# A change to a kernel

A Trainium2 kernel in raw Bass. Each change is traced through the code before it is run; then its result is given, and at the end why.

## The inputs

From the reference program:

~~~python
D_MODEL = 1024
BATCH = 1
SEQ = 1024
DEPTH = 1
DEC_BATCH = 8
DEC_SEQ = 8
PAST_LEN = 2048
PAGE_SIZE = 128
N_HEADS = 8
NOPE_DIM = 64
ROPE_DIM = 32
V_HEAD = 64
Q_LORA = 384
KV_LORA = 256
ATTN_WIDTH = N_HEADS * V_HEAD
CONV_CH = 512
CONV_K = 31
IN_WIDTH = Q_LORA + KV_LORA + ROPE_DIM + 2 * CONV_CH
MIX_WIDTH = ATTN_WIDTH + CONV_CH
D_FF = ((8 * D_MODEL // 3 + 255) // 256) * 256
PLE_DIM = 256
ROPE_THETA = 10000.0
Q_BLOCK = 128
EPS = 1e-6
NEG_INF = -1e30
SCALE = 1.0 / math.sqrt(NOPE_DIM + ROPE_DIM)
kernel_name = "hymba_conformer_mla_decoder_step"
F32 = jnp.float32
_drawn_inputs = setup_inputs
def setup_inputs(seed: int = 0) -> dict:
    key = jax.random.key(seed)
    ks = iter(jax.random.split(key, 48))
    def nrm(shape, scale=1.0):
        return jax.random.normal(next(ks), shape, F32) * scale
    def gain(n):
        return 1.0 + nrm((DEPTH, n), 0.05)
    n_pages = PAST_LEN // PAGE_SIZE
    n_used = DEC_BATCH * n_pages
    n_pool = n_used + n_used // 4
    page_table = jax.random.permutation(next(ks), n_pool)[:n_used].reshape(DEC_BATCH, n_pages).astype(jnp.int32)
    return {
        "x_prompt": nrm((BATCH, SEQ, D_MODEL)),
        "x_sample": nrm((DEC_BATCH, DEC_SEQ, D_MODEL)),
        "cache_ckv": nrm((DEPTH, n_pool, PAGE_SIZE, KV_LORA)),
        "cache_kpe": nrm((DEPTH, n_pool, PAGE_SIZE, ROPE_DIM)),
        "state_conv": nrm((DEPTH, DEC_BATCH, CONV_K - 1, CONV_CH), 0.5),
        "page_table": page_table,
        "p_prompt": nrm((DEPTH, BATCH, SEQ, PLE_DIM)),
        "p_sample": nrm((DEPTH, DEC_BATCH, DEC_SEQ, PLE_DIM)),
        "norm_mix": gain(D_MODEL),
        "w_in": nrm((DEPTH, D_MODEL, IN_WIDTH), D_MODEL ** -0.5),
        "q_lora_norm": gain(Q_LORA),
        "w_uq": nrm((DEPTH, Q_LORA, N_HEADS * (NOPE_DIM + ROPE_DIM)), Q_LORA ** -0.5),
        "kv_norm": gain(KV_LORA),
        "w_uk": nrm((DEPTH, KV_LORA, N_HEADS * NOPE_DIM), KV_LORA ** -0.5),
        "w_uv": nrm((DEPTH, KV_LORA, N_HEADS * V_HEAD), KV_LORA ** -0.5),
        "q_nope_norm": gain(NOPE_DIM),
        "k_nope_norm": gain(NOPE_DIM),
        "q_pe_norm": gain(ROPE_DIM),
        "k_pe_norm": gain(ROPE_DIM),
        "conv_w": nrm((DEPTH, CONV_K, CONV_CH), CONV_K ** -0.5),
        "conv_b": nrm((DEPTH, CONV_CH), 0.02),
        "conv_ln_g": gain(CONV_CH),
        "conv_ln_b": nrm((DEPTH, CONV_CH), 0.02),
        "norm_out_attn": gain(ATTN_WIDTH),
        "norm_out_conv": gain(CONV_CH),
        "w_out": nrm((DEPTH, MIX_WIDTH, D_MODEL), MIX_WIDTH ** -0.5),
        "norm_ffn": gain(D_MODEL),
        "w_gate": nrm((DEPTH, D_MODEL, D_FF), D_MODEL ** -0.5),
        "w_up": nrm((DEPTH, D_MODEL, D_FF), D_MODEL ** -0.5),
        "w_down": nrm((DEPTH, D_FF, D_MODEL), D_FF ** -0.5),
        "norm_ple": gain(D_MODEL),
        "w_ple_gate": nrm((DEPTH, D_MODEL, D_MODEL), D_MODEL ** -0.5),
        "w_ple_proj": nrm((DEPTH, PLE_DIM, D_MODEL), PLE_DIM ** -0.5),
    }
def setup_inputs(seed=0):
    import zlib
    import numpy as np
    out = dict(_drawn_inputs(seed))
    spreads = {}
    factors = {'q_pe_norm': 6.385,
     'conv_ln_b': 5.203,
     'norm_ple': 8.0,
     'q_nope_norm': 4.556,
     'k_nope_norm': 3.422}
    for name, (base, spread) in spreads.items():
        noise = np.random.default_rng([zlib.crc32(name.encode()), seed]).standard_normal(out[name].shape)
        drawn = base * np.exp(spread * noise) if base else spread * noise
        out[name] = __import__('jax').numpy.asarray(drawn.astype(out[name].dtype))
    for name, factor in factors.items():
        out[name] = (out[name] * factor).astype(out[name].dtype)
    return out
~~~

## The kernel

This version passes the check below. Parts that the changes do not touch are left out, as marked.

~~~python
from contextlib import ExitStack, contextmanager
import numpy as np
import concourse.bass as bass
from concourse import mybir
P = 128
DM = 1024
SEQ = 1024
NSEQ, TQ = 8, 8
NS = NSEQ * TQ
PAST, PAGE = 2048, 128
NPAGE = PAST // PAGE
NH, DN, DR, DV = 8, 64, 32, 64
# ... lines 13 to 23 left out
NT = TILES + 1
NTOK = SEQ + NS
KC = DM // P
# ... lines 27 to 60 left out
KH = KC // 2
GATE_LOADS = 64
# ... lines 63 to 104 left out
COLS = {}
for _n, _k in (("norm_out_attn", 4), ("norm_out_conv", 4), ("norm_ffn", 8),
               ("norm_ple", 8), ("conv_b", 4)):
    COLS[_n] = (sum(k for _, k in COLS.values()), _k)
NCOL = sum(k for _, k in COLS.values())
# ... lines 110 to 118 left out
        before = self.n
# ... lines 120 to 124 left out
def build(nc, A, O):
    ctx = ExitStack()
    with ctx:
# ... lines 128 to 132 left out
        ident = sb("ident", [P, P])
        mhalf = sb("mhalf", [P, 4 * NH])
        gcol = sb("gcol", [P, NCOL])
# ... lines 136 to 249 left out
        at = R.at
# ... lines 251 to 271 left out
        at = R.at
# ... lines 273 to 297 left out
        q_bd = R.take(NSEQ, 4, NS)
# ... lines 299 to 305 left out
        kpeT = R.take(P)
# ... lines 307 to 311 left out
        m_part = R.take(NS)
        m_three = R.take(NS)
        m_row = R.take(P)
# ... lines 315 to 366 left out
        F = {}
# ... lines 368 to 391 left out
        B_full = {"B11": F["B11"][0], "B21": F["B21"][0], "B22": F["B22"][0], "T1": F["B11"][0], "T2": T2_full, "T3": F["B12"][0], "T4": F["B21"][0]}
# ... lines 393 to 395 left out
        B_lo = {"B11": window("B11_lo", shared_end + N2, (KH, TH), F32R), "B21": window("B21_lo", shared_end + 3 * N2, (KH, TH), F32R),
                "B22": F["B22"][1], "T1": F["B11"][1], "T2": T2_lo, "T3": F["B12"][1], "T4": F["B21"][1]}
        A_hi, A_lo = {}, {}
        for name, at in (("S3", NT * DM), ("A22", NT * DM + DM), ("A11", s_low_end), ("A12", s_low_end + DM), ("S4", s_low_end + 2 * DM),
                         ("S2", s_low_end + 3 * DM), ("S1", s_low_end + 4 * DM)):
# ... lines 401 to 404 left out
        s2t = window("s2t", raw_at + 4 * DM, (KH, P), F32)
        assert raw_at + 4 * DM + KH * P <= shared_end
        s3t = window("s3t", shared_end + 4 * N2, (KH, P), F32)
        assert shared_end + 4 * N2 + KH * P <= b_keep_end
        act_at = h_end + 3 * N2
        act_v = [window("act0", act_at, (NTOK,), F32), act1_late]
        U2 = [window("U2_0", act_at + NTOK, (TH,), F32), window("U2_1", u2_1_at, (TH,), F32)]
        assert act_at + NTOK + TH <= arena_cols
        V5 = v5_late
        A_raw = [{"A11": w[:, 0, 0:KH], "A12": w[:, 0, KH:KC], "A21": w[:, 1, 0:KH], "A22": w[:, 1, KH:KC]} for w in w_raw]
        A_from = [{"A11": r["A11"], "A12": r["A12"], "A22": r["A22"], "S1": r["A21"], "S2": s2t, "S3": s3t, "S4": r["A12"]} for r in A_raw]
        slot_at = [shared_end + i * N2 for i in range(4)] + [h_end + 2 * N2, h_end + N2]
        dn_raw = [window(f"dn_raw{i}", at, (2, HALF), F32) for i, at in enumerate(slot_at)]
        dn_lo_r = [window(f"dn_lo{i}", at, (2, HALF), F32R) for i, at in enumerate(slot_at)]
        dn_hi = [split_at(f"dn_hi{i}", at + 2 * HALF, 2, HALF) for i, at in enumerate(slot_at)]
        as_raw = [window("as_raw0", raw_at, (KT, NS), F32), window("as_raw1", b_keep_end + 3 * N2, (KT, NS), F32)]
        as_r = [as_split0.rearrange("p (k c) -> p k c", c=P), window("as_split1", b_keep_end + 3 * N2 + KT * NS, (KT, P), F32R)]
        wt = x2[:, 0:2, :]
# ... lines 423 to 432 left out
        w_pg = [window(f"w_pg{i}", at, (KC // 2, DM), F32) for i, at in enumerate(pg_at)]
        w_pg_lo_r = [window(f"w_pg_lo{i}", at, (KC // 2, DM), F32R) for i, at in enumerate(pg_at)]
# ... lines 435 to 447 left out
        ps = ctx.enter_context(nc.psum_tensor("ps", [P, 8, 512], F32))
        S = {}
        def s_(name):
            if name not in S:
                S[name] = sem(name)
            return S[name]
# ... lines 454 to 495 left out
        def W_COLS(b):
            return slice(QC, CW) if b % 2 == 0 else slice(0, CW - QC)
        def Q_COLS(b):
            return slice(CW - QC, CW) if b % 2 == 0 else slice(0, QC)
        def OUT_COLS(b):
            n, q = NH // 2 * DN, QC
            return (slice(0, n), slice(n, n + q)) if b % 2 == 0 else (slice(q, n + q), slice(0, q))
        K0, PT_BANK, PE_BANK, O_BANK = 0, 4, 6, 7
        KPE_AT = CW - QC
        def KPE_BANK(b, q):
            return K0 + 3 if 4 * b + q < 4 * NSEQ - 1 else K0 + 1
        def QKV(i, n):
            return n if i == 0 else 3 * i - 1 + n
        def rows_of(t):
            return P if t < TILES else NS
# ... lines 511 to 513 left out
        def nt_dve_mean(dve, stage, n, rows, col):
            dve.wait_ge(s_(stage + "_sumsq"), n)
            nc.vector.tensor_scalar(st(col + 1)[0:rows], st(col)[0:rows], 1.0 / DM, EPS, ALU.mult,
                                    ALU.add).then_inc(s_(stage + "_ms"), 1)
# ... lines 518 to 525 left out
        def nt_pe(pe, stage, n, rows, src, bank):
            pe.wait_ge(s_(stage + "_xn"), n)
            for k in range(KC):
                last = nc.tensor.transpose(ps[:, bank + k // 4, (k % 4) * P:(k % 4) * P + rows],
                                           src[0:rows, k * P:(k + 1) * P], ident[0:rows, 0:rows])
            last.then_inc(s_(stage + "_xT"), 1)
        def nt_dve_gain(dve, stage, n, rows, bank, gain, out):
            dve.wait_ge(s_(stage + "_xT"), n)
            g0 = COLS[gain][0] if isinstance(gain, str) else gain
# ... lines 535 to 546 left out
        def FIRST_A(n, name):
            return 1 + FIRST_LEFT.index((n, name))
# ... lines 549 to 552 left out
        def h_pieces(i):
            at, r = i * P, rows_of(OUT_TILES[i])
            cut = min(max(TH - at, 0), r)
            return [(th, at + r0 - th * TH, r0, r1) for th, r0, r1 in ((0, 0, cut), (1, cut, r)) if r1 > r0]
# ... lines 557 to 807 left out
        def _(pool):
# ... lines 809 to 852 left out
            def k_rope(i):
# ... lines 854 to 858 left out
                nc.gpsimd.tensor_copy(kh[0:r, :, DN:DQ], kr[0:r, t, :].unsqueeze(1).to_broadcast([r, NH, DR])).then_inc(s_("khr_ready"), 1)
# ... lines 860 to 869 left out
            for i in range(4):
                pool.wait_ge(s_("w_high"), W_HIGH(f"wl{i}"))
                k = slice(2 * i, 2 * i + 2)
                nc.gpsimd.tensor_tensor(wl_lo_r[:, k, :], wl_raw[:, k, :], wl_hi[:, k, :], ALU.subtract).then_inc(s_("w_low_pool"), 1)
# ... lines 874 to 900 left out
            nc.gpsimd.tensor_copy(ident_r, ident[:, :]).then_inc(s_("self_place"), 1)
# ... lines 902 to 906 left out
            def low_qk(c, p):
# ... lines 908 to 916 left out
                nc.gpsimd.tensor_tensor(v, raw.rearrange("p t n -> p (t n)"), hi[0:DQ, :], ALU.subtract).then_inc(s_("qk_low"), 1)
# ... lines 918 to 926 left out
            def low_q(b):
                pool.wait_ge(s_("w_high"), W_HIGH(f"cq{b}"))
                nc.gpsimd.tensor_tensor(cq(cw_lo_r, b), q_of(b), cq(cw_hi, b), ALU.subtract).then_inc(s_("w_low_pool"), 1)
            pool.wait_ge(s_("w_high"), W_HIGH("cw"))
            nc.gpsimd.tensor_tensor(cw_lo_r[:, :, :, QC:CW - QC], w_uk[:, :, :].rearrange("p k (a n) -> p k a n", a=2), cw_hi[:, :, :, QC:CW - QC], ALU.subtract)
# ... lines 932 to 935 left out
            nc.gpsimd.memset(q_bd, 0.0).then_inc(s_("self_place"), 1)
            nc.gpsimd.tensor_tensor(ident2, ident[:, 0:NS], ident[:, NS:2 * NS], ALU.add).then_inc(s_("self_place"), 1)
            def ln_pool(n, rows):
                pool.wait_ge(s_("var_ready"), n)
                nc.gpsimd.tensor_tensor(st(6)[0:rows], st(7)[0:rows], mhalf[0:rows, 0:1], ALU.pow).then_inc(s_("rstd_ln"), 1)
            def mix_pool(n, rows):
                pool.wait_ge(s_("msm_ready"), n)
                nc.gpsimd.tensor_tensor(st(22, 2)[0:rows], st(20, 2)[0:rows], mhalf[0:rows, 0:2], ALU.pow).then_inc(s_("rstd_m"), 1)
            def weight_sum(name, s):
                r = A_raw[s]
                out, a, b, op = {"S3": (s3t, r["A11"], r["A21"], ALU.subtract), "S1": (r["A21"], r["A21"], r["A22"], ALU.add),
                                 "S2": (s2t, r["A21"], r["A11"], ALU.subtract), "S4": (r["A12"], r["A12"], s2t, ALU.subtract)}[name]
                nc.gpsimd.tensor_tensor(out, a, b, op).then_inc(s_("s_sums"), 1)
            def weight_sums(n, loads, s, before):
                pool.wait_ge(s_(f"gate_loaded{s}"), GATE_LOADS + loads)
                if before is not None:
                    pool.wait_ge(s_("a_split"), before)
                weight_sum("S3", s)
                weight_sum("S1", s)
                pool.wait_ge(s_("s_sums"), 4 * n + 2)
                weight_sum("S2", s)
            def last_sum(n, s, ready):
                pool.wait_ge(s_("s_sums"), 4 * n + 3)
                pool.wait_ge(s_("a_split"), ready)
                weight_sum("S4", s)
            for b in range(NSEQ):
                for q, (g0, g1) in enumerate(STAT_PAGES):
                    pool.wait_ge(s_("msk_ready"), NSTAT * b + q + 1)
                    nc.gpsimd.tensor_tensor(rstd_k[:, g0:g1, :], ms_k[:, g0:g1, :],
                                            mhalf[:, 0:(g1 - g0) * NH].rearrange("p (g h) -> p g h", h=NH), ALU.pow).then_inc(s_("rstdk_ready"), 1)
# ... lines 966 to 973 left out
            for j in range(1, NT):
                if j + 1 < NT:
                    ln_pool(j + 2, rows_of(OUT_TILES[j + 1]))
                    mix_pool(j + 2, rows_of(OUT_TILES[j + 1]))
                if j == NT - 1:
                    pool.wait_ge(s_("m_xn"), NT)
                    pool.wait_ge(s_("c_wout_done"), NT - 1)
                    weight_sums(0, 32, 0, None)
                nt_pool(pool, "c", j, P, 0)
            last_sum(0, 0, FIRST_A(0, "A12"))
            nt_pool(pool, "c", NT, NS, 0)
            pool.wait_ge(s_("b_dve"), 1 + B_DVE.index("low T3B"))
            weight_sums(1, 32, 1, FIRST_A(0, "S3"))
            last_sum(1, 1, FIRST_A(1, "A12"))
            with pool.Fori(1, GROUPS) as g:
                for s in range(2):
                    weight_sums(2 * g + s, 32 * g + 32, s, 2 * NP * g + (NP * (s - 1) + 1 + PRODUCTS.index("P7")))
                    last_sum(2 * g + s, s, 2 * NP * g + (NP * s + 1 + PRODUCTS.index("P2")))
            def low_pg(i, k):
                nc.gpsimd.tensor_tensor(w_pg_lo_r[i][:, k, :], w_pg[i][:, k, :], w_pg_hi[i][:, k, :], ALU.subtract).then_inc(s_("w_low_pool"), 1)
            def low_pp(k):
                nc.gpsimd.tensor_tensor(w_pp_lo_r[:, k, :], w_pp[:, k, :], w_pp_hi[:, k, :], ALU.subtract).then_inc(s_("w_low_pool"), 1)
# ... lines 996 to 1003 left out
            for j, t in enumerate(PLE_TILES):
                nt_pool(pool, "c", NT + j + 1, rows_of(t), 0)
        @block.scalar
        def _(act):
# ... lines 1008 to 1015 left out
            def high_x(t):
# ... lines 1017 to 1019 left out
                nc.scalar.activation(hA_hi_r[:, :, t * P:t * P + r], src, ACT.Copy).then_inc(s_("act_high"), 1)
            def high_gw(c, u=slice(0, 2)):
# ... lines 1022 to 1026 left out
                nc.scalar.activation(gw_hi_r[c % 2][:, :, u, :], gw_raw[c % 2][:, :, u, :], ACT.Copy).then_inc(s_("w_high"), 1)
# ... lines 1028 to 1033 left out
            def high_wl(i):
                act.wait_ge(s_("wl_loaded"), 16)
                k = slice(2 * i, 2 * i + 2)
                nc.scalar.activation(wl_hi_r[:, k, :], wl_raw[:, k, :], ACT.Copy).then_inc(s_("w_high"), 1)
# ... lines 1038 to 1116 left out
            nc.scalar.activation(gout[0:NS, 1, :], ps[0:NS, GOUT_BANK + 1, :], ACT.Copy).then_inc(s_("gout_ready"), 1)
            for t in range(1, NT):
# ... lines 1119 to 1125 left out
                if t == 3:
                    act.wait_ge(s_("wq_loaded"), 16)
                    nc.scalar.activation(wq_hi_r, wq_raw, ACT.Copy).then_inc(s_("w_high"), 1)
# ... lines 1129 to 1138 left out
            def qT_copy(i):
# ... lines 1140 to 1143 left out
                nc.scalar.activation(dst, src, ACT.Copy, scale=gq_col[0:DQ, :]).then_inc(s_("qT_ready"), 1)
            def copy_qk(i):
# ... lines 1146 to 1148 left out
                nc.scalar.activation(qh[0:r, :, :].rearrange("p (a h) d -> p a (h d)", a=2), ps[0:r, Q_BANK:Q_BANK + 2, 0:QL],
                                     ACT.Copy).then_inc(s_("qk_copied"), 1)
# ... lines 1151 to 1155 left out
                nc.scalar.activation(kh[0:r, :, 0:DN], ps[0:r, K_BANK, :].rearrange("p (h d) -> p h d", d=DN),
                                     ACT.Copy).then_inc(s_("qk_copied"), 1)
            def kT_copy(i):
# ... lines 1159 to 1162 left out
                nc.scalar.activation(dst, src, ACT.Copy).then_inc(s_("kT_ready"), 1)
# ... lines 1164 to 1197 left out
            def long_copy(k):
                _, _, i, hp = unit_of(1, k)
                act.wait_ge(s_("pt_done"), turned(1, k))
                nc.scalar.activation(pT_long(hp, i), ps[:, 6, 0:(i - 3) * P].rearrange("p (j c) -> p j c", c=P), ACT.Copy).then_inc(s_("ptB_ready"), 1)
            def short_act(k):
                c, _, i, hp = unit_of(0, k)
                act.wait_ge(s_("pt_done"), turned(0, k))
                nc.scalar.activation(pT_short(c, hp, i), ps[:, 7, 0:(i + 1) * P].rearrange("p (j c) -> p j c", c=P), ACT.Copy).then_inc(s_("ptB_ready"), 1)
# ... lines 1206 to 1215 left out
            nc.scalar.activation(q_abs, ps[:, 5:5 + LC, :].rearrange("p a (h n) -> p a h n", h=NH), ACT.Copy).then_inc(s_("abs_ready"), 1)
# ... lines 1217 to 1230 left out
            nc.scalar.activation(cw_hi_r[:, :, :, QC:CW - QC], w_uk[:, :, :].rearrange("p k (a n) -> p k a n", a=2), ACT.Copy).then_inc(s_("w_high"), 1)
            def high_q(b):
                out = cw_hi_r[:, :, :, Q_COLS(b)].rearrange("p k a (h q) -> p (k a) h q", q=TQ)
                nc.scalar.activation(out, q_abs[:, :, :, b * TQ:(b + 1) * TQ].rearrange("p k (a h) q -> p (k a) h q", a=2), ACT.Copy).then_inc(s_("w_high"), 1)
# ... lines 1235 to 1240 left out
            def high_pair(p):
# ... lines 1242 to 1244 left out
                nc.scalar.activation(pT_hi_r[p % 2], ps[:, PT_BANK + p % 2, :].rearrange("p (a c) -> p a c", c=P), ACT.Copy).then_inc(s_("ctr_ready"), 1)
            def page_square(b, g):
# ... lines 1247 to 1251 left out
                if b >= 1:
                    act.wait_ge(s_("sc_used"), 4 * (b - 1) + g // 4 + 1)
                nc.scalar.activation(ksq[n % 2].rearrange("p (a n) -> p a n", a=2), ps[:, bank:bank + 2, kc], ACT.Square)
                nc.scalar.activation(s_raw[:, g, :].rearrange("p (a n) -> p a n", a=2), ps[:, bank:bank + 2, qc], ACT.Copy).then_inc(s_("ksq_ready"), 1)
            def kpe_copy(b, q):
                act.wait_ge(s_("kpT_done"), 4 * b + q + 1)
                nc.scalar.activation(kpeT, ps[:, KPE_BANK(b, q), KPE_AT:KPE_AT + P], ACT.Copy).then_inc(s_("kpT_ready"), 1)
# ... lines 1259 to 1283 left out
            def x2_square(i):
                t, r = OUT_TILES[i], rows_of(OUT_TILES[i])
                act.wait_ge(s_("x2_ready"), i + 1)
                if i >= 1:
                    act.wait_ge(s_("c_xT"), i)
                nt_act(act, "c", i + 1, x2[0:r, t, :], r, 0, xn2)
# ... lines 1290 to 1295 left out
            def high_b(name):
                what, part = name[0:-1], name[-1]
                nc.scalar.activation(b_cols(B_hi[what][1], part), b_cols(B_full[what], part), ACT.Copy).then_inc(s_("b_high"), 1)
# ... lines 1299 to 1329 left out
            def chunk_copy(c):
                act.wait_ge(s_("yT_done"), c + 1 if c == 0 else c + 2)
                nc.scalar.activation(conv_tok[:, 0:TILES, c * P:(c + 1) * P],
                                     ps[:, 2:4, :].rearrange("p a (k c) -> p (a k) c", c=P), ACT.Copy).then_inc(s_("yT_ready"), 1)
# ... lines 1334 to 1336 left out
            nc.scalar.activation(conv_tok[0:NS, TILES, :], ps[0:NS, O_BANK, :], ACT.Copy).then_inc(s_("yT_ready"), 1)
# ... lines 1338 to 1349 left out
            for j in range(1, NT):
                high_m(j, 0)
                if j == 1:
                    high_m(j, 1)
                    act.wait_ge(s_("pv_s_done"), NSEQ + 1)
                    nc.scalar.activation(attn_tok[0:NS, TILES, :], ps[0:NS, 4, :], ACT.Copy).then_inc(s_("s_done"), 1)
# ... lines 1356 to 1361 left out
                x2_square(j - 1)
                if j == NT - 4:
                    act.wait_ge(s_("c_hT"), 3)
                    act.wait_ge(s_("m_xn"), 5)
                    high_b("B11A")
                if j == NT - 3:
                    act.wait_ge(s_("c_hT"), 5)
                    high_b("B11B")
                if j == NT - 2:
                    act.wait_ge(s_("m_xn"), NT - 1)
                    high_b("B21A")
                    high_b("B21B")
                if j == NT - 1:
                    act.wait_ge(s_("gate_loaded0"), GATE_LOADS + 32)
                    act.wait_ge(s_("c_wout_half"), 1)
                    high_a("A11", 0)
                    high_a("A12", 0)
                    act.wait_ge(s_("s_sums"), 3)
                    high_a("S2", 0)
            def copy_p1(s, bank):
                nc.scalar.activation(two(U2[s]), bank_pair(bank), ACT.Copy).then_inc(s_("p1_copied"), 1)
            def silu_11(s):
                nc.scalar.activation(act_v[s][:, 0:TH], act_v[s][:, 0:TH], ACT.Silu).then_inc(s_("silu_done"), 1)
            def silu_12():
                nc.scalar.activation(V5, V5, ACT.Silu).then_inc(s_("silu_done"), 1)
            act.wait_ge(s_("c_wout_done"), NT)
            act.wait_ge(s_("c_hT"), 7)
            high_b("B22A")
            x2_square(NT - 1)
            act.wait_ge(s_("gate_loaded1"), GATE_LOADS + 32)
            act.wait_ge(s_("prod_done"), FIRST(0, "P1"))
            high_a("A11", 1)
            copy_p1(0, 0)
            act.wait_ge(s_("b_dve"), 1 + B_DVE.index("T2b"))
            high_b("T2A")
            act.wait_ge(s_("prod_done"), FIRST(0, "P2"))
            high_a("A12", 1)
            act.wait_ge(s_("s_sums"), 1 + FIRST_SUMS.index((0, "S4")))
            high_a("S4", 0)
            act.wait_ge(s_("prod_done"), FIRST(1, "P1"))
            copy_p1(1, 2)
            act.wait_ge(s_("c_hT"), NT)
            high_b("B22B")
            high_a("S1", 0)
# ... lines 1406 to 1409 left out
            high_a("S3", 0)
# ... lines 1411 to 1415 left out
            high_a("A22", 0)
            act.wait_ge(s_("c_xT"), NT)
# ... lines 1418 to 1421 left out
            act.wait_ge(s_("s_sums"), 1 + FIRST_SUMS.index((1, "S2")))
# ... lines 1423 to 1431 left out
            act.wait_ge(s_("s_sums"), 1 + FIRST_SUMS.index((1, "S4")))
# ... lines 1433 to 1435 left out
            act.wait_ge(s_("gate_loaded0"), GATE_LOADS + 64)
# ... lines 1437 to 1439 left out
            act.wait_ge(s_("s_sums"), 4 * 2 + 3)
# ... lines 1441 to 1446 left out
            act.wait_ge(s_("s_sums"), 4 * 2 + 4)
# ... lines 1448 to 1452 left out
            def pair_act(g, s, last):
# ... lines 1454 to 1458 left out
                if not last:
                    act.wait_ge(s_(f"gate_loaded{1 - s}"), 32 * g + (GATE_LOADS + 32 + 32 * s))
# ... lines 1461 to 1465 left out
                if not last:
                    done(g, s, "P6")
                    act.wait_ge(s_("s_sums"), 8 * g + (4 * s + 4 + 3))
# ... lines 1469 to 1474 left out
                    act.wait_ge(s_("s_sums"), 8 * g + (4 * s + 4 + 4))
# ... lines 1476 to 1482 left out
            def high_step(i):
                s, n = i % DN_RING, i // DN_RING + 1
                act.wait_ge(s_(f"slot_loaded{s}"), SLOT_PAGES[s] + 32 * n)
                nc.scalar.activation(dn_hi[s][1], dn_raw[s], ACT.Copy).then_inc(s_("a_high"), 1)
# ... lines 1487 to 1491 left out
            def high_pg(i, k):
                act.wait_ge(s_(f"w_pg_loaded{i}"), (96, 64)[i])
                nc.scalar.activation(w_pg_hi_r[i][:, k:k + 2, :], w_pg[i][:, k:k + 2, :], ACT.Copy).then_inc(s_("w_high"), 1)
            def x_square(j):
                t = PLE_TILES[j]
                if j >= 1:
                    act.wait_ge(s_("c_xT"), NT + j)
                act.wait_ge(s_("dn_evac"), DN_EVAC["P2", 3] if j >= 4 else DN_EVAC["P4", 3])
                nt_act(act, "c", NT + j + 1, x2[0:rows_of(t), t, :], rows_of(t), 0, xn4)
            def high_p(j):
                r = rows_of(PLE_TILES[j])
                act.wait_ge(s_("ppT_done"), j + 1)
                nc.scalar.activation(p_hi_r[:, :, 0:r], ps[:, PP_BANK[j], 0:2 * P].rearrange("p (k c) -> p k c", c=P)[:, :, 0:r], ACT.Copy).then_inc(s_("m_high"), 1)
            for i in range(DN_LEAD, len(DN_STEPS)):
# ... lines 1506 to 1508 left out
                if i == dn_first("P5") + 9:
                    nc.scalar.activation(w_pp_hi_r, w_pp, ACT.Copy).then_inc(s_("w_high"), 1)
# ... lines 1511 to 1530 left out
        def _(dve):
# ... lines 1532 to 1536 left out
            def low_x(t):
# ... lines 1538 to 1541 left out
                nc.vector.tensor_tensor(hA_lo_r[:, :, c], src, hA_hi[:, :, c], ALU.subtract).then_inc(s_("token_split"), 1)
# ... lines 1543 to 1557 left out
            def taps(count):
                for _ in range(count):
# ... lines 1560 to 1562 left out
                    if k == 0:
                        if c >= 1:
                            dve.wait_ge(s_("y_ready_c"), c)
                        dve.wait_ge(s_("glu_ready"), 1 + max(j for j, (cc, _) in enumerate(UNITS) if cc <= c))
# ... lines 1567 to 1740 left out
            nc.vector.tensor_tensor(s_self[0:NS, :, :, :].rearrange("p h b q -> p h (b q)"),
                                    ps[0:NS, 2, :].rearrange("p (h n) -> p h n", h=NH),
                                    self_mask[:, :].unsqueeze(1).to_broadcast([NS, NH, NS]), ALU.add).then_inc(s_("self_ready"), 1)
            dve.wait_ge(s_("self_ready"), 1)
            def row_max(g, k):
                dve.wait_ge(s_("scores_done"), seq_of(g, k) + 1)
                if g == 0:
# ... lines 1748 to 1751 left out
                    nc.vector.tensor_tensor_reduce(out=row, in0=row, in1=short_mask[:, 4 * P - cols:4 * P], scale=-1.0, scalar=3e38,
                                                   op0=ALU.add, op1=ALU.min, accum_out=nmax_of(g, k)).then_inc(s_("nmax_ready"), 1)
# ... lines 1754 to 1799 left out
            def max_three(b, s):
                dve.wait_ge(s_("sc_used"), 4 * b + 3)
                ch.link(nc.vector.tensor_reduce(m_three, s_tok[s][:, 0:12, :].rearrange("p g n -> p n g"), AXX, ALU.max))
            def col_max(b, s):
                ch.link(nc.vector.tensor_reduce(m_part, s_tok[s][:, 12:NPAGE + 1, :].rearrange("p g n -> p n g"), AXX, ALU.max))
                nc.vector.tensor_tensor(m_part, m_three, m_part, ALU.max).then_inc(s_("mpart_ready"), 1)
            def row_of_max(b, s):
                dve.wait_ge(s_("max_done"), 2 * b + 1)
                ch.link(nc.vector.reduce_max(st(107)[0:NS], ps[0:NS, O_BANK, 0:P], AXX))
                nc.vector.tensor_copy(m_row[0:NS, :], st(107)[0:NS].to_broadcast([NS, P])).then_inc(s_("mrow_ready"), 1)
            def shift(b, s):
                dve.wait_ge(s_("max_done"), 2 * b + 2)
                nc.vector.tensor_tensor(s_tok[s], s_tok[s], ps[:, O_BANK, P:P + NS].unsqueeze(1).to_broadcast([P, NPAGE + 1, NS]),
                                        ALU.subtract).then_inc(s_("s_shift"), 1)
            def out_lat(b, s):
                dve.wait_ge(s_("pv_s_done"), b + 1)
                ch.link(nc.vector.tensor_copy(st(102), ps[:, O_BANK, KL:KL + 1]))
                nc.vector.tensor_copy(st(103)[0:NS], st(102)[NS:P])
                ch.link(nc.vector.tensor_copy(st(103)[NS:P], st(102)[0:NS]))
                ch.link(nc.vector.tensor_tensor(st(104), st(102), st(103), ALU.add))
                ch.link(nc.vector.reciprocal(st(105), st(104)))
                nc.vector.tensor_scalar(o_lat, ps[:, O_BANK, 0:KL], st(105), None, ALU.mult).then_inc(s_("olat_ready"), 1)
            def out_latT(b, s):
                dve.wait_ge(s_("olT_done"), b + 1)
                for c in range(LC):
                    last = nc.vector.tensor_copy(oT_lat[:, c, :, bass.ds(b, 1), :].rearrange("p h a q -> p (h a) q"),
                                                 ps[:, O_BANK, c * NS:(c + 1) * NS].rearrange("p (h q) -> p h q", q=TQ))
                last.then_inc(s_("olT_ready"), 1)
            def quad(b, s, q):
                dve.wait_ge(s_("rstdk_ready"), NSTAT * b + (q + 1 if q < 3 else NSTAT))
                dve.wait_ge(s_("sc_done"), 4 * b + q + 1)
                ch.link(nc.vector.tensor_tensor(s_part, s_raw[:, 4 * q:4 * q + 4, :].rearrange("p g (h q) -> p g h q", q=TQ),
                                                rstd_k[:, 4 * q:4 * q + 4, :].unsqueeze(3).to_broadcast([P, 4, NH, TQ]), ALU.mult))
                nc.vector.tensor_tensor(s_tok[s][:, 4 * q:4 * q + 4, :], s_part.rearrange("p g h q -> p g (h q)"),
                                        ps[:, PE_BANK, 0:4 * NS].rearrange("p (g n) -> p g n", n=NS), ALU.add).then_inc(s_("sc_used"), 1)
            def last_quad(b, s):
                quad(b, s, 3)
                ch.link(nc.vector.tensor_copy(s_tok[s][:, NPAGE, :].rearrange("p (h q) -> p h q", q=TQ),
                                              s_self[:, :, bass.ds(b, 1), :].rearrange("p h a q -> p (h a) q")))
                dve.wait_ge(s_("sc_used"), 4 * b + 4)
                col_max(b, s)
            def low_pair(p):
                dve.wait_ge(s_("ctr_ready"), p + 1)
                nc.vector.tensor_tensor(pT_lo_r[p % 2], ps[:, PT_BANK + p % 2, :].rearrange("p (a c) -> p a c", c=P), pT_hi[p % 2], ALU.subtract).then_inc(s_("clo_ready"), 1)
            def low_wo(k):
                dve.wait_ge(s_("w_high"), W_HIGH(f"wo{k}"))
                nc.vector.scalar_tensor_tensor(wo_lo_r[:, k, :], w_out[:, k, :], gcol[:, COLS["norm_out_attn"][0] + k:COLS["norm_out_attn"][0] + k + 1],
                                               wo_hi_r[k].bitcast(F32), ALU.mult, ALU.subtract).then_inc(s_("w_low_dve"), 1)
            def low_m(i, half):
                r = rows_of(OUT_TILES[i])
                dve.wait_ge(s_("m_high"), 2 * i + half + 1)
                k = slice(4 * half, 4 * half + 4)
                low = m_hi_r[:, k, NS:P] if r == NS else m_lo_r[:, k, 0:r]
                nc.vector.tensor_tensor(low, ps[:, M_BANK(i) + half, :].rearrange("p (k c) -> p k c", c=P)[:, :, 0:r], m_hi[:, k, 0:r],
                                        ALU.subtract).then_inc(s_("m_hT"), 1)
            def centre(i):
                t, r = OUT_TILES[i], slice(0, rows_of(OUT_TILES[i]))
# ... lines 1857 to 1861 left out
                nc.vector.tensor_scalar(conv_n[r, :], conv_tok[r, t, :], st(5)[r], None, ALU.subtract).then_inc(s_("centred"), 1)
            def variance(i):
                r = slice(0, rows_of(OUT_TILES[i]))
                dve.wait_ge(s_("var_sumsq"), i + 1)
                nc.vector.tensor_scalar(st(7)[r], st(24)[r], 1.0 / CC, EPS, ALU.mult, ALU.add).then_inc(s_("var_ready"), 1)
            def layer_norm(i):
# ... lines 1868 to 1872 left out
                nc.vector.tensor_tensor(conv_n[r, :], conv_n[r, :], ln_b[r, :], ALU.add).then_inc(s_("ln_ready"), 1)
            def mix_stat(i):
                r = slice(0, rows_of(OUT_TILES[i]))
                dve.wait_ge(s_("mix_sumsq"), i + 1)
                nc.vector.tensor_scalar(st(20, 2)[r], st(16, 2)[r], 1.0 / CC, EPS, ALU.mult, ALU.add).then_inc(s_("msm_ready"), 1)
# ... lines 1878 to 1901 left out
            def gain_h(i):
                dve.wait_ge(s_("c_xT"), i + 1)
                if i == 0:
                    dve.wait_ge(s_("pv_s_done"), NSEQ + 1)
                g0 = COLS["norm_ffn"][0]
                for b in range(2):
                    for th, at, r0, r1 in h_pieces(i):
                        rows = ps[:, 4 + b, :].rearrange("p (k c) -> p k c", c=P)[:, :, r0:r1]
                        g = gcol[:, g0 + 4 * b:g0 + 4 * b + 4].unsqueeze(2).to_broadcast([P, 4, r1 - r0])
                        last = nc.vector.tensor_tensor(F[f"B{b + 1}{th + 1}"][0][:, :, at:at + r1 - r0], rows, g, ALU.mult)
                last.then_inc(s_("c_hT"), 1)
            def low_a(n, name, s):
                dve.wait_ge(s_("a_high"), n)
                a_low(name, s).then_inc(s_("a_split"), 1)
            def first_low(n, name):
                low_a(FIRST_A(n, name), name, n)
            def sum_b(name):
                b_sum(nc.vector, name).then_inc(s_("b_dve"), 1)
            def low_b(name):
                dve.wait_ge(s_("b_high"), 1 + HIGH_B.index(name))
                b_low(nc.vector, name).then_inc(s_("b_dve"), 1)
            def summed(name):
                dve.wait_ge(s_("b_dve"), 1 + B_DVE.index(name))
            def seq_dve(b, s, prev):
                for g in range(NPAGE):
# ... lines 1927 to 1937 left out
                    for g0, g1 in STAT_PAGES:
                        if g == g1 - 1:
                            dve.wait_ge(s_("ksum_done"), NPAGE * b + g + 1)
                            nc.vector.tensor_scalar(ms_k[:, g0:g1, :], ms_k[:, g0:g1, :], 1.0, DN * EPS,
                                                    ALU.mult, ALU.add).then_inc(s_("msk_ready"), 1)
# ... lines 1943 to 1989 left out
            for j in range(1, NT):
# ... lines 1991 to 1995 left out
                elif j == NT - 1:
                    dve.wait_ge(s_("m_xn"), NT)
                    low_b("B21A")
# ... lines 1999 to 2003 left out
                if j + 1 < NT:
                    mix_stat(j + 1)
                nt_dve_mean(dve, "c", j, rows_of(OUT_TILES[j - 1]), 0)
                if j >= 2:
                    gain_h(j - 2)
                if j + 1 < NT:
                    mix_scale(j + 1)
                nt_dve_scale(dve, "c", j, x2[0:rows_of(OUT_TILES[j - 1]), OUT_TILES[j - 1], :], rows_of(OUT_TILES[j - 1]), 0, xn2)
                if j == NT - 3:
                    dve.wait_ge(s_("m_xn"), NT - 2)
                    low_b("B11A")
                if j == NT - 2:
                    dve.wait_ge(s_("c_hT"), 6)
                    low_b("B11B")
            low_b("B21B")
            dve.wait_ge(s_("c_hT"), 7)
            sum_b("T1b")
            sum_b("T3a")
            first_low(0, "A11")
            first_low(0, "A12")
            summed("T1b")
            sum_b("T2b")
            sum_b("T3b")
            first_low(0, "S2")
            summed("T2a")
            sum_b("T4a")
            residual(NT - 1)
            gain_h(NT - 2)
            nt_dve_mean(dve, "c", NT, NS, 0)
            first_low(1, "A11")
            nt_dve_scale(dve, "c", NT, x2[0:NS, TILES, :], NS, 0, xn2)
            dve.wait_ge(s_("c_hT"), NT - 1)
            sum_b("T1c")
            summed("T1c")
            sum_b("T2c")
            sum_b("T3c")
            first_low(1, "A12")
            first_low(0, "S4")
            summed("T3c")
            low_b("B22A")
            gain_h(NT - 1)
            dve.wait_ge(s_("c_hT"), NT)
# ... lines 2046 to 2050 left out
            low_b("B22B")
            sum_b("T4b")
            summed("T4b")
            low_b("T2A")
# ... lines 2055 to 2057 left out
            low_b("T2B")
            def result(out, bank, add):
                nc.vector.tensor_tensor(two(out), bank_pair(bank), two(add), ALU.add).then_inc(s_("c_done"), 1)
# ... lines 2061 to 2129 left out
            def low_step(i):
                s = i % DN_RING
                dve.wait_ge(s_("a_high"), NP * PAIRS + i + 1)
                nc.vector.tensor_tensor(dn_lo_r[s], dn_raw[s], dn_hi[s][0], ALU.subtract).then_inc(s_("a_split"), 1)
            def act_sums(g):
# ... lines 2135 to 2137 left out
                nc.vector.tensor_tensor(act_sum[:, 0, :], halves[0][:, 1, :], halves[1][:, 1, :], ALU.add).then_inc(s_("sum_ready"), 1)
                nc.vector.tensor_tensor(act_sum[:, 2, :], halves[0][:, 0, :], halves[0][:, 1, :], ALU.subtract).then_inc(s_("sum_ready"), 1)
                dve.wait_ge(s_("sum_ready"), 8 * g + 1)
                nc.vector.tensor_tensor(act_sum[:, 1, :], act_sum[:, 0, :], halves[0][:, 0, :], ALU.subtract).then_inc(s_("sum_ready"), 1)
                dve.wait_ge(s_("sum_ready"), 8 * g + 3)
                nc.vector.tensor_tensor(act_sum[:, 3, :], halves[1][:, 0, :], act_sum[:, 1, :], ALU.subtract).then_inc(s_("sum_ready"), 1)
            def wt_sums(g, base):
                b = {f"B{k + 1}{n + 1}": wt[:, k, n * HALF:(n + 1) * HALF] for k in range(2) for n in range(2)}
                dve.wait_ge(s_("out_proj_loaded"), 32 * g + 48)
                nc.vector.tensor_tensor(b["B11"], b["B12"], b["B11"], ALU.subtract).then_inc(s_("sum_ready"), 1)
                nc.vector.tensor_tensor(b["B12"], b["B22"], b["B12"], ALU.subtract).then_inc(s_("sum_ready"), 1)
                dve.wait_ge(s_("sum_ready"), 8 * g + (base + 2))
                nc.vector.tensor_tensor(b["B22"], b["B22"], b["B11"], ALU.subtract).then_inc(s_("sum_ready"), 1)
                dve.wait_ge(s_("sum_ready"), 8 * g + (base + 3))
                nc.vector.tensor_tensor(b["B21"], b["B21"], b["B22"], ALU.subtract).then_inc(s_("sum_ready"), 1)
            def sample_split(h):
# ... lines 2154 to 2158 left out
                nc.vector.tensor_tensor(as_r[h][:, :, NS:P], as_raw[h], as_r[h].bitcast(F32)[:, :, 0:NS], ALU.subtract).then_inc(s_("sum_ready"), 1)
# ... lines 2160 to 2227 left out
            def part_h4(j, b):
# ... lines 2229 to 2232 left out
                g0 = COLS["norm_ple"][0] + 4 * b
# ... lines 2234 to 2322 left out
        def _(pe):
            ch = Chain(pe, None)
            mm, tr = nc.tensor.matmul, nc.tensor.transpose
# ... lines 2326 to 2643 left out
            def kpe_T(b, q):
                out = ps[:, KPE_BANK(b, q), KPE_AT:KPE_AT + P]
                tr(out, kpe[b % 2][:, 4 * q:4 * q + 4, :].rearrange("p g r -> p (g r)"), ident[:, :]).then_inc(s_("kpT_done"), 1)
            def page_K(b, g):
# ... lines 2648 to 2659 left out
                for a in range(2):
                    for k in range(LC):
                        c, w = n % 2 * LC + k, W_COLS(b)
                        last = split_mm(ps[:, K0 + 2 * (n % 2) + a, 0:CW - QC], (pT_hi_r[n // 2 % 2][:, c, :], pT_lo_r[n // 2 % 2][:, c, :]),
                                        (cw_hi_r[:, k, a, w], cw_lo_r[:, k, a, w]), start=(k == 0), stop=(k == LC - 1))
                last.then_inc(s_("k_done"), 1)
            def kpe_scores(b, q):
                if 4 * b + q >= 1:
                    pe.wait_ge(s_("sc_used"), 4 * b + q)
                if b == 0 and q == 0:
                    pe.wait_ge(s_("abs_ready"), 4)
                pe.wait_ge(s_("kpT_ready"), 4 * b + q + 1)
                mm(ps[:, PE_BANK, 0:4 * NS], kpeT, q_bd[:, b, :, :].rearrange("p g n -> p (g n)"), start=True, stop=True).then_inc(s_("sc_done"), 1)
            def m_T(i):
                r = rows_of(OUT_TILES[i])
                if i >= 1:
                    pe.wait_ge(s_("m_hT"), 2 * i)
                else:
                    pe.wait_ge(s_("clo_ready"), NPAGE * NSEQ // 2)
                nt_pe(pe, "m", i + 1, r, mixn, M_BANK(i))
            def h_T(i):
                if i >= 1:
                    pe.wait_ge(s_("c_hT"), i)
# ... lines 2683 to 2721 left out
                    if b and g == 9:
                        pv(b - 1, 1 - s)
                    if b and g == 15:
                        lat_T(b - 1)
            def chunk_T(b, c):
                if b >= 0:
                    pe.wait_ge(s_("ksq_ready"), NPAGE * b + NPAGE)
                pe.wait_ge(s_("y_ready_c"), c + 1)
                for t in range(TILES):
                    last = tr(ps[:, 2 + t // 4, (t % 4) * P:(t % 4 + 1) * P], y_of(c)[:, t * P:(t + 1) * P], ident[:, :])
                last.then_inc(s_("yT_done"), 1)
            def max_T(b):
                pe.wait_ge(s_("mpart_ready"), b + 1)
                mm(ps[0:NS, O_BANK, 0:P], m_part, ident[:, :], start=True, stop=True).then_inc(s_("max_done"), 1)
            def max_B(b):
                pe.wait_ge(s_("mrow_ready"), b + 1)
                mm(ps[:, O_BANK, P:P + NS], m_row[0:NS, :], ident[0:NS, 0:NS], start=True, stop=True).then_inc(s_("max_done"), 1)
            def pv(b, s):
                pe.wait_ge(s_("ptok_ready"), b + 1)
                for g in range(NPAGE + 1):
                    h = slice(NS * (g % 2), NS * (g % 2) + NS)
                    last = mm(ps[h, O_BANK, 0:KL + 1], p_tok[:, g, :], pages[s][:, g, :], start=(g < 2), stop=(g >= NPAGE - 1))
                last.then_inc(s_("pv_s_done"), 1)
            def lat_T(b):
                pe.wait_ge(s_("olat_ready"), b + 1)
                for k in range(LC):
                    last = mm(ps[:, O_BANK, k * NS:(k + 1) * NS], o_lat[:, k * P:(k + 1) * P], ident2, start=True, stop=True)
# ... lines 2749 to 2754 left out
            for c in range(CCH):
                last = tr(ps[0:NS, O_BANK, c * P:(c + 1) * P], y_s[:, c, :, :].rearrange("p b q -> p (b q)"), ident[:, :])
# ... lines 2757 to 2791 left out
            def first(n, name, bank):
                b = RIGHT[name]
                pe.wait_ge(s_("a_split"), FIRST_A(n, LEFT[name]))
# ... lines 2795 to 2809 left out
            pe.wait_ge(s_("c_hT"), NT)
# ... lines 2811 to 2827 left out
            def product(g, s, i):
                name = PRODUCTS[i]
                pe.wait_ge(s_("a_split"), 2 * NP * g + (NP * s + i + 1))
# ... lines 2831 to 2878 left out
            for i, (p, k) in enumerate(DN_STEPS):
                s = i % DN_RING
                pe.wait_ge(s_("a_split"), NP * PAIRS + i + 1)
# ... lines 2882 to 2979 left out
~~~

## The check

Each version is built for the chip and then run in the instruction-level simulator with its race detector on. The run must end, and the outputs must be finite and agree with the reference within bounds. A version can fail by a data race, a semaphore race, a deadlock, NaN or inf, wrong values, a read of memory that it has not written, or a refusal by the build. The simulator fills memory that was never written with NaN and refuses most reads of bytes that still belong to an earlier tile.

## Change 1, to the kernel above

~~~diff
--- before.py
+++ after.py
@@ -502,6 +502,11 @@
             return (slice(0, n), slice(n, n + q)) if b % 2 == 0 else (slice(q, n + q), slice(0, q))
         K0, PT_BANK, PE_BANK, O_BANK = 0, 4, 6, 7
         KPE_AT = CW - QC
+        SC_AT = KPE_AT + P
+        def sc_cols(b, q):
+            if 4 * b + q == 4 * NSEQ - 1:
+                return ps[:, PE_BANK, 0:4 * NS].rearrange("p (g n) -> p g n", n=NS)
+            return ps[:, K0:K0 + 4, SC_AT:SC_AT + NS]
         def KPE_BANK(b, q):
             return K0 + 3 if 4 * b + q < 4 * NSEQ - 1 else K0 + 1
         def QKV(i, n):
@@ -1831,7 +1836,7 @@
                 ch.link(nc.vector.tensor_tensor(s_part, s_raw[:, 4 * q:4 * q + 4, :].rearrange("p g (h q) -> p g h q", q=TQ),
                                                 rstd_k[:, 4 * q:4 * q + 4, :].unsqueeze(3).to_broadcast([P, 4, NH, TQ]), ALU.mult))
                 nc.vector.tensor_tensor(s_tok[s][:, 4 * q:4 * q + 4, :], s_part.rearrange("p g h q -> p g (h q)"),
-                                        ps[:, PE_BANK, 0:4 * NS].rearrange("p (g n) -> p g n", n=NS), ALU.add).then_inc(s_("sc_used"), 1)
+                                        sc_cols(b, q), ALU.add).then_inc(s_("sc_used"), 1)
             def last_quad(b, s):
                 quad(b, s, 3)
                 ch.link(nc.vector.tensor_copy(s_tok[s][:, NPAGE, :].rearrange("p (h q) -> p h q", q=TQ),
@@ -2669,7 +2674,14 @@
                 if b == 0 and q == 0:
                     pe.wait_ge(s_("abs_ready"), 4)
                 pe.wait_ge(s_("kpT_ready"), 4 * b + q + 1)
-                mm(ps[:, PE_BANK, 0:4 * NS], kpeT, q_bd[:, b, :, :].rearrange("p g n -> p (g n)"), start=True, stop=True).then_inc(s_("sc_done"), 1)
+                out = sc_cols(b, q)
+                if 4 * b + q == 4 * NSEQ - 1:
+                    mm(ps[:, PE_BANK, 0:4 * NS], kpeT, q_bd[:, b, :, :].rearrange("p g n -> p (g n)"), start=True, stop=True).then_inc(s_("sc_done"), 1)
+                    return
+                for g in range(4):
+                    r = slice(g * DR, (g + 1) * DR)
+                    last = mm(out[:, g, :], kpeT[r, :], q_bd[r, b, g, :], start=True, stop=True)
+                last.then_inc(s_("sc_done"), 1)
             def m_T(i):
                 r = rows_of(OUT_TILES[i])
                 if i >= 1:
@@ -2726,16 +2738,17 @@
             def chunk_T(b, c):
                 if b >= 0:
                     pe.wait_ge(s_("ksq_ready"), NPAGE * b + NPAGE)
+                    pe.wait_ge(s_("sc_used"), 4 * b + 3)
                 pe.wait_ge(s_("y_ready_c"), c + 1)
                 for t in range(TILES):
                     last = tr(ps[:, 2 + t // 4, (t % 4) * P:(t % 4 + 1) * P], y_of(c)[:, t * P:(t + 1) * P], ident[:, :])
                 last.then_inc(s_("yT_done"), 1)
             def max_T(b):
                 pe.wait_ge(s_("mpart_ready"), b + 1)
-                mm(ps[0:NS, O_BANK, 0:P], m_part, ident[:, :], start=True, stop=True).then_inc(s_("max_done"), 1)
+                tr(ps[0:NS, O_BANK, 0:P], m_part, ident[:, :]).then_inc(s_("max_done"), 1)
             def max_B(b):
                 pe.wait_ge(s_("mrow_ready"), b + 1)
-                mm(ps[:, O_BANK, P:P + NS], m_row[0:NS, :], ident[0:NS, 0:NS], start=True, stop=True).then_inc(s_("max_done"), 1)
+                tr(ps[:, O_BANK, P:P + NS], m_row[0:NS, :], ident[0:NS, 0:NS]).then_inc(s_("max_done"), 1)
             def pv(b, s):
                 pe.wait_ge(s_("ptok_ready"), b + 1)
                 for g in range(NPAGE + 1):
~~~

### Trace

1. Hunks in order.
- Column helpers: `SC_AT = KPE_AT + P`, and `sc_cols(b, q)`, giving columns `SC_AT:SC_AT + NS` of banks 0 to 3, or bank 6 for the last quad.
- `quad` (DVE): its PSUM operand becomes `sc_cols(b, q)`; `sc_used` stays.
- `kpe_scores` (PE): one K=128, N=256 matmul becomes four K=32, N=64 matmuls, one per bank; `sc_done` moves to the fourth. The last quad keeps the old form.
- `chunk_T` (PE): an added wait on `sc_used` for `b >= 0`.
- `max_T`, `max_B` (PE): matmul by identity becomes `tr` in bank 7.

2. Width. `OUT_COLS` gives n = 8 // 2 * 64 = 256 and q = QC. The query columns hold half the heads times TQ: 4 * 8 = 32, so QC = 32. With `W_COLS` taking QC:CW on even sequences and 0:CW-QC on odd ones, each output holds 256 + 32 = 288 columns, so CW = 320. Then `KPE_AT` = 288, the page transpose takes 288:416, and the scores take 416:480. A bank holds 512 fp32. Page output, transposed kpe and scores are byte-disjoint, and each N=64 matmul stays in one bank.

3. Is the split product the same? `kpeT` comes from the transpose of `kpe[...4 * q:4 * q + 4, :].rearrange("p g r -> p (g r)")`, so partitions 32g to 32g+31 hold page g. The old product used all 128 partitions against `q_bd[:, b, :, :]`, cleared by `nc.gpsimd.memset(q_bd, 0.0)`, and named for a block diagonal. Its fill lines are left out. With the block g on partitions 32g, `q_bd[r, b, g, :]` is the only nonzero part for output g. For g = 0, 1, 3 the slices are 0:32, 32:64, 96:128. Each matmul gives [128, 64]; the removed terms are zeros. Values agree, and no newly read byte is unwritten, because the old matmul read all of `q_bd[:, b]`.

4. Legality of row tiles. Both operands of matmul g start at partition 32g, one of 0, 32, 64, 96, which the Trainium skill's TensorE page allows. Outputs cover all 128 partitions. The PSUM page warns that two row tiles may not write one bank × quadrant at once; here g goes to bank g, so the four differ. The same TensorE page says matmuls complete in program order, so `last.then_inc(s_("sc_done"), 1)` covers all four.

5. `start=True` and has_written bits. Each score matmul clears the bits of its whole bank. Does it cut a page accumulation? `page_K` runs k = 0 to LC-1 for each `a` and then does `last.then_inc(s_("k_done"), 1)`; the group is closed inside the call, unless a call sits in its omitted head, which is before the products. The score group is a single matmul. Later page groups clear bits only, and score data stays. No partial sum is lost.

6. Score reuse. Scores of (b, q) for 4b+q = 1 wait `sc_used` >= 1, for 4b+q = 14 wait 14, for 30 wait 30. Each is the previous quad's add, whose DVE read of the old columns ends with that increment. Quad (0,0) waits `sc_done` >= 1, and quad (7,2) waits 31. At (7,3), 4b+q = 31 equals 4 * 8 - 1, so writer and reader both choose bank 6; the reader waits `sc_done` >= 32. Both branches use the same test, and the DVE operand is [128, 4, 64] either way, matching `s_part`. Only one DVE input is in PSUM.

7. Does another writer hit columns 416:480 of banks 0 to 3 while quad reads? Pages write 0:288 and `kpe_T` writes 288:416, so neither does by bytes. `chunk_T` writes banks 2 and 3 across all 512 columns. For b = 7 the new wait is 31, covering quads up to (7,2), and (7,3) is in bank 6. For a smaller b the wait covers (b,2); (b,3) would be open if its scores were issued before `chunk_T(b, c)`. `kpe_T(b, 3)` for b < 7 writes bank 3 at 288:416, which `chunk_T` also overwrites, and its old waits covered only `ksq_ready` and `y_ready_c`; this fits scores (b,3) being issued after it or no such call at all. The call sites are left out, so this stays open.

8. And the bank itself? While quad (b, q) reads banks 0 to 3, PE may go on with `page_K`, whose printed products use `K0 + 2 * (n % 2) + a`. No printed line makes `page_K` wait for this `sc_used`; `kpe_scores` waits for it only a quad later. `page_square` on ACT waits for the preceding sequence's quad. The PSUM page says PE writing and DVE reading one bank × quadrant at once is PSUM_COLLISION even at disjoint columns. On hardware this is the serious question. Lines at the head of `page_K` are left out, so an order there cannot be shown or denied.

9. Does anything in the starting version bear on that? `kpe_T` has no wait in its body and writes bank 3 at columns 288:416, the bank where odd pages are written at 0:288 and read by `page_square`. `kpe_copy` reads bank 3 after `kpT_done`. So the design already shares a K bank by disjoint columns between PE writes and ACT reads, with whatever order the omitted heads supply. This is evidence on how the banks are shared, not proof; the new sharing adds DVE as a third party and three more banks. Suspicion not closed.

10. First use. Before sequence 0, bank 2 was read whole by the DVE add for `s_self` (`ps[0:NS, 2, :]`). Scores (0,0) wait `abs_ready` >= 4 and `kpT_ready` >= 1. Bank 2 must also be free for the first odd page, which overlaps those bytes; if the scores follow that page in PE order its wait serves them too. The placement is left out.

11. The new wait in `chunk_T` could close a cycle. For b = 7 it needs quad (7,2), which needs `sc_done` 31 and `rstdk_ready`. The `rstdk_ready` chain uses `ksum_done` and `msk_ready`, up to page 15 at most, and `chunk_T` already waits `ksq_ready` 128. DVE's quad (7,2) does not read y of the chunk; `y_ready_c` comes from `taps`, also on DVE. A cycle through the chunk's consumer would need it ahead of that quad; the printed consumer `chunk_copy` is on ACT, after `page_square` 127 has been counted. No cycle is visible.

12. `max_T`: `tr(out[64,128], m_part[128,64], ident[128,128])` has the shape `nt_pe` uses: input rows set the identity size. `max_B`: input [64,128], identity [64,64], output [128,64]. Both are fp32, so the transpose output dtype fits PSUM, and both read the same bytes after the same waits, `mpart_ready` and `mrow_ready`. `row_of_max` reads 0:P of rows 0:64, and `shift` reads P:P+NS. The next `pv` sets `start=(g < 2)`, one for each partition half, so leftover bits do no harm.

13. Weighing. Shapes, row tiles, values, buffer reuse, the last quad and the transposes all hold. The riskiest new access is the quad's read of banks 0 to 3 beside the following pages' writes; by bytes it is closed by columns 416:480 lying above `KPE_AT + P`, and by `pe.wait_ge(s_("sc_used"), 4 * b + q)` for the next scores. By bank it is closed by no printed line. Second is `chunk_T` with a middle b. The forecast leans to a pass; a race over a shared bank would be the first failure if it does not hold.

Verdict before the run: it passes the check (chance of passing: 57 in 100).

### Result

The version failed with a data race.

~~~text
PsumBankConflict: PSUM bank conflict (core 0): Activation READ(ps) and the earlier PE WRITE(ps) both use PSUM bank 0, partitions 0-31, and nothing orders them: the earlier instruction is PE instruction #2434 and engine Activation is only synchronized with PE instructions through #2433.
Prior Instruction I-13047 :  PE Matmult wait:S[kpT_ready]>=1 out=[dt.float32@ps_set+416:[[4096, 128], [1, 64]]] in=[dt.float32@arena_set+7057:[[50560, 32], [1, 64]], dt.float32@arena_set+36536:[[50560, 32], [1, 128]]] start_tensor_calc=True stop_tensor_calc=True tile_size=(32, 128) tile_position=(0, 0) 
Current Instruction I-5515 : ACT Activation wait:S[ksum_done]>=5 out=[dt.float32@arena_set+36664:[[50560, 128], [1, 512]]] in=[dt.float32@ps_set:[[4096, 128], [512, 2], [1, 256]], 0, 1, 0] func=ActivationFunctionType.Square 
~~~

## Why change 1 failed

Another version passed the same check. Against the failing version (the hunks that bear on the fault; 9 others are left out):

~~~diff
--- before.py
+++ after.py
@@ -502,11 +503,6 @@
             return (slice(0, n), slice(n, n + q)) if b % 2 == 0 else (slice(q, n + q), slice(0, q))
         K0, PT_BANK, PE_BANK, O_BANK = 0, 4, 6, 7
         KPE_AT = CW - QC
-        SC_AT = KPE_AT + P
-        def sc_cols(b, q):
-            if 4 * b + q == 4 * NSEQ - 1:
-                return ps[:, PE_BANK, 0:4 * NS].rearrange("p (g n) -> p g n", n=NS)
-            return ps[:, K0:K0 + 4, SC_AT:SC_AT + NS]
         def KPE_BANK(b, q):
             return K0 + 3 if 4 * b + q < 4 * NSEQ - 1 else K0 + 1
         def QKV(i, n):
@@ -1836,7 +1850,7 @@
                 ch.link(nc.vector.tensor_tensor(s_part, s_raw[:, 4 * q:4 * q + 4, :].rearrange("p g (h q) -> p g h q", q=TQ),
                                                 rstd_k[:, 4 * q:4 * q + 4, :].unsqueeze(3).to_broadcast([P, 4, NH, TQ]), ALU.mult))
                 nc.vector.tensor_tensor(s_tok[s][:, 4 * q:4 * q + 4, :], s_part.rearrange("p g h q -> p g (h q)"),
-                                        sc_cols(b, q), ALU.add).then_inc(s_("sc_used"), 1)
+                                        ps[:, PE_BANK, 0:4 * NS].rearrange("p (g n) -> p g n", n=NS), ALU.add).then_inc(s_("sc_used"), 1)
             def last_quad(b, s):
                 quad(b, s, 3)
                 ch.link(nc.vector.tensor_copy(s_tok[s][:, NPAGE, :].rearrange("p (h q) -> p h q", q=TQ),
@@ -2674,14 +2688,7 @@
                 if b == 0 and q == 0:
                     pe.wait_ge(s_("abs_ready"), 4)
                 pe.wait_ge(s_("kpT_ready"), 4 * b + q + 1)
-                out = sc_cols(b, q)
-                if 4 * b + q == 4 * NSEQ - 1:
-                    mm(ps[:, PE_BANK, 0:4 * NS], kpeT, q_bd[:, b, :, :].rearrange("p g n -> p (g n)"), start=True, stop=True).then_inc(s_("sc_done"), 1)
-                    return
-                for g in range(4):
-                    r = slice(g * DR, (g + 1) * DR)
-                    last = mm(out[:, g, :], kpeT[r, :], q_bd[r, b, g, :], start=True, stop=True)
-                last.then_inc(s_("sc_done"), 1)
+                mm(ps[:, PE_BANK, 0:4 * NS], kpeT, q_bd[:, b, :, :].rearrange("p g n -> p (g n)"), start=True, stop=True).then_inc(s_("sc_done"), 1)
             def m_T(i):
                 r = rows_of(OUT_TILES[i])
                 if i >= 1:
~~~

`kpe_scores` now writes its first product with `mm(out[:, g, :], kpeT[r, :], q_bd[r, b, g, :], ...)` into column 416 of bank 0, the reported PE write; `tile_position=(0, 0)`, 32 rows and `kpT_ready` >= 1 fit g = 0 of the first quad. Banks 0 to 3 also hold the page keys: `page_square` on ACT reads `ps[:, bank:bank + 2, kc]`, printed as two banks of 256 columns from bank 0.

That read is ordered after PE instruction #2433, likely the end of the page's products. The score matmul is #2434. It waits only for `abs_ready` and `kpT_ready` (for later quads also `sc_used`), and nothing makes it wait for that square or the square for it. The wait `ksum_done` >= 5 would fit a page near 6, likely.

The rule is in the message and on the PSUM page: engines must be ordered by bank × quadrant, not by byte; columns 0:288 against 416:480 does not help. The same page reports wrong reads and PSUM_COLLISION even at disjoint columns, so results on a chip can be wrong (not run).

The repair removes `sc_cols` and returns the product and the `quad` read to `PE_BANK`. That cures it: this phase's printed reader of bank 6 is `quad`, and `sc_used` protects reuse.

The trace in hindsight. Step 8 found the right rule but paired the wrong engines. It followed the DVE read of the scores against later page products, and mentioned `page_square` only for a wait on the preceding sequence's quad. It never asked what orders the score write against that ACT read of the same banks. Step 7 had listed only other writers, and step 6 only `quad` as a reader. The printed waits of `kpe_scores` contain no `ksq_ready`, and the four outputs cover both page bank pairs, so a page just finished lies in a bank the scores write.

Step 9 took the passing `kpe_T` sharing as evidence on how the banks are shared; it noted the three more banks and left the suspicion open, but named only DVE as the added party, not the new PE write against ACT's reads of those banks. Step 13 named the quad's read as the riskiest access, which is not the one reported, and forecast a pass with its bank question closed by no line. The DVE-against-`page_K` exposure of step 8 and the `chunk_T` doubt of step 7 are not in the passing version, where the scores sit in bank 6.

To carry over. When an output moves into free columns of PSUM banks already in use, list every engine that reads or writes each bank × quadrant and find what orders each pair; disjoint columns order nothing.
